# A change to a kernel

A Trainium2 kernel in Tile. Each change is traced through the code before it is run; then its result is given, and at the end why.

## The inputs

From the reference program:

~~~python
D_MODEL = 1024
BATCH = 1
SEQ = 512
DEPTH = 1
R_HEADS = 8
R_HEAD_DIM = 64
R_WIDTH = R_HEADS * R_HEAD_DIM
DECAY_LORA = 64
ICLR_LORA = 64
GATE_LORA = 160
LNX_EPS = 64e-5
R_COLS = 3 * R_WIDTH + DECAY_LORA + ICLR_LORA + GATE_LORA
N_Q_HEADS = 8
N_KV_HEADS = 2
GQA = N_Q_HEADS // N_KV_HEADS
HEAD_DIM = 64
N_WIDTH = N_Q_HEADS * HEAD_DIM
KV_WIDTH = N_KV_HEADS * HEAD_DIM
N_COLS = N_WIDTH + 6 * KV_WIDTH + 3 * N_Q_HEADS
CMP_BLOCK = 32
CMP_STRIDE = 16
CMP_HIDDEN = 256
SEL_BLOCK = 64
SEL_TOPK = 16
WINDOW = 512
Q_BLOCK = 128
ROPE_THETA = 500000.0
ROT_DIM = HEAD_DIM // 4
IN_COLS = R_COLS + N_COLS
MIX_WIDTH = R_WIDTH + N_WIDTH
D_FF = ((8 * D_MODEL + 3 * 256 - 1) // (3 * 256)) * 256
NORM_EPS = 1e-6
MASK = -1e30
FORCE = 1e6
kernel_name = "hymba_rwkv7_nsa_hybrid_layer"
~~~

The reference program's inputs, by name, type and shape:

~~~text
x: float32 [1, 512, 1024]
positions: int32 [1, 512]
norm_mix: float32 [1, 1024]
w_in: float32 [1, 1024, 3128]
mu_shift: float32 [1, 1824]
w0: float32 [1, 512]
w2: float32 [1, 64, 512]
a0: float32 [1, 512]
a2: float32 [1, 64, 512]
g2: float32 [1, 160, 512]
k_k: float32 [1, 512]
k_a: float32 [1, 512]
r_k: float32 [1, 8, 64]
lnx_w: float32 [1, 512]
lnx_b: float32 [1, 512]
pe_k: float32 [1, 32, 64]
wk1: float32 [1, 2048, 256]
bk1: float32 [1, 256]
wk2: float32 [1, 256, 64]
pe_v: float32 [1, 32, 64]
wv1: float32 [1, 2048, 256]
bv1: float32 [1, 256]
wv2: float32 [1, 256, 64]
w_out: float32 [1, 1024, 1024]
norm_ffn: float32 [1, 1024]
w_gate: float32 [1, 1024, 2816]
w_up: float32 [1, 1024, 2816]
w_down: float32 [1, 2816, 1024]
norm_final: float32 [1024]
~~~

## The kernel

This version passes the check below.

~~~python
import math
from contextlib import ExitStack
import concourse.bass as bass
import concourse.tile as tile
from concourse import mybir
from concourse._compat import with_exitstack
F32 = mybir.dt.float32
F32R = mybir.dt.float32r
BF16 = mybir.dt.bfloat16
I32 = mybir.dt.int32
AF = mybir.ActivationFunctionType
OP = mybir.AluOpType
AX = mybir.AxisListType
PSUM = bass.MemoryType.PSUM
S, D = 512, 1024
NT, KB = S // 128, D // 128
RW, NW = 512, 512
RCOLS, INC = 1824, 3128
DFF = 2816
HD = 64
NCH = S // 64
EPS, LNX_EPS = 1e-6, 64e-5
MASK = -1e30
DECAY = math.exp(-0.5)
INV_FREQ = [1.0, 0.1939227432012558, 0.03760603070259094, 0.007292664609849453, 0.0014142135623842478,
            0.00027424818836152554, 5.3182957344688475e-05, 1.0313385246263351e-05]
TWO_PI = 6.283185
def turn_parts(n, bits=12):
    from fractions import Fraction
    pi = Fraction(314159265358979323846264338327950288419716939937510582097494459, 10 ** 62)
    rest, parts, unit = 1 / (2 * pi), [], Fraction(1, 2 ** 14)
    for _ in range(n):
        q = int(rest / unit)
        parts.append(float(q * unit))
        rest -= q * unit
        unit /= 2 ** bits
    return parts
@with_exitstack
def hybrid_layer(ctx: ExitStack, tc: tile.TileContext, x, positions, norm_mix, w_in, mu_shift, w0, w2, a0, a2,
                 g2, k_k, k_a, r_k, lnx_w, lnx_b, pe_k, wk1, bk1, wk2, pe_v, wv1, bv1, wv2, w_out, norm_ffn,
                 w_gate, w_up, w_down, norm_final, out):
    nc = tc.nc
    PE, DVE, ACT, POOL = nc.tensor, nc.vector, nc.scalar, nc.gpsimd
    sb = ctx.enter_context(tc.tile_pool(name="sb", bufs=1))
    pp = ctx.enter_context(tc.tile_pool(name="pp", bufs=1, space=PSUM))
    PS_BUFS = {"ra": 2, "rb": 1, "pj": 2, "s": 2, "o": 1}
    def ps(tag, shape=(128, 512), dtype=F32):
        return pp.tile(list(shape), dtype, name="ps_" + tag, tag=tag, bufs=PS_BUFS[tag])
    SB_BUFS = {"L": 4, "b8": 6, "t4": 3, "t2": 3, "wraw": 2, "whi": 2, "wlo": 2}
    def st(shape, tag, bufs=1, dtype=F32):
        return sb.tile(list(shape), dtype, name=tag, tag=tag, bufs=SB_BUFS.get(tag, bufs))
    xf = x.rearrange("b s d -> (b s) d")
    of = out.rearrange("b s d -> (b s) d")
    w_in, w_out, w_gate, w_up, w_down = (w.rearrange("l a b -> (l a) b") for w in (w_in, w_out, w_gate, w_up, w_down))
    def bcast_row(v):
        return bass.AP(tensor=v.tensor, offset=v.offset, ap=[[0, 128], [1, D]])
    def load(src, n):
        b = src.shape[0] // 128
        raw = st([128, 2048], "wraw")[:, 0:b * n].rearrange("p (k n) -> p k n", n=n)
        nc.sync.dma_start(raw, src.rearrange("(k p) n -> p k n", p=128))
        return raw
    kvw = RCOLS + NW
    ident = st([128, 128], "ident")
    POOL.memset(ident, 1.0)
    POOL.affine_select(ident, ident, pattern=[[1, 128]], compare_op=OP.is_equal, fill=0.0, base=0, channel_multiplier=-1)
    eps_t = st([128, 3], "eps")
    POOL.memset(eps_t[:, 0:1], EPS)
    POOL.memset(eps_t[:, 1:2], LNX_EPS)
    ACT.activation(eps_t[:, 2:3], eps_t[:, 0:1], AF.Sqrt)
    xt = st([128, NT, D], "L")
    gain = st([128, D], "t4")
    raw0 = st([128, 2048], "wraw").rearrange("p (k n) -> p k n", n=256)
    w0v = w_in[:, kvw:kvw + 256].rearrange("(k p) n -> p k n", p=128)
    nc.sync.dma_start(xt[:, 0], xf[0:128])
    nc.sync.dma_start(gain, bcast_row(norm_mix))
    for k in (0, 4):
        nc.sync.dma_start(raw0[:, k:k + 4], w0v[:, k:k + 4])
    for t in range(1, NT):
        nc.sync.dma_start(xt[:, t], xf[t * 128:(t + 1) * 128])
    raw1 = load(w_in[:, 1536:1792], 256)
    scr = st([128, 520], "t2")
    rows, per, posf4 = scr[0:64, 0:128], scr[0:32, 128:256], scr[0:4, 256:384]
    posi = scr[0:4, 384:512].bitcast(I32)
    POOL.memset(rows, 0.0)
    row0 = {}
    at = 0
    for name, v, n in (("mu", mu_shift, 14), ("w0", w0, 4), ("a0", a0, 4), ("k_k", k_k, 4), ("k_a", k_a, 4),
                       ("r_k", r_k, 4), ("lnx_w", lnx_w, 4), ("lnx_b", lnx_b, 4), ("bk1", bk1, 2), ("bv1", bv1, 2)):
        row0[name] = at
        nc.sync.dma_start(rows[at:at + n, :], bass.AP(tensor=v.tensor, offset=v.offset, ap=[[128, n], [1, 128]]))
        at += n
        if name == "mu":
            nc.sync.dma_start(rows[at:at + 1, 0:32], bass.AP(tensor=v.tensor, offset=v.offset + 1792, ap=[[32, 1], [1, 32]]))
            at += 1
    nc.sync.dma_start(posi, positions.rearrange("b (t p) -> (b t) p", p=128))
    cm = st([128, 1024], "t4")
    wc2 = cm[:, 0:256].rearrange("p (a u d) -> p a u d", a=2, u=2)
    posci = st([64, 1], "posci", dtype=I32)
    POOL.memset(posci, 0)
    for g in range(2):
        nc.sync.dma_start(posci[g * 32:g * 32 + 31], bass.AP(tensor=positions.tensor, offset=positions.offset + 31,
                                                               ap=[[16, 31], [1, 1]]))
    for a, w in enumerate((pe_k, pe_v)):
        nc.sync.dma_start(per[a * 16:(a + 1) * 16], w.rearrange("l (j q) d -> (l j) (q d)", q=2))
    lora = st([128, RW], "lora")
    nc.sync.dma_start(lora[0:64], w2.rearrange("l a b -> (l a) b"))
    nc.sync.dma_start(lora[64:128], a2.rearrange("l a b -> (l a) b"))
    g2m = g2.rearrange("l a b -> (l a) b")
    g2a = st([128, RW], "g2a")
    g2b = st([32, RW], "g2b")
    nc.sync.dma_start(g2a, g2m[0:128])
    nc.sync.dma_start(g2b, g2m[128:160])
    for a, w in enumerate((wk2, wv2)):
        nc.sync.dma_start(wc2[:, a], w.rearrange("l (u p) d -> p (l u) d", p=128))
    def split(src, hi, lo, pool=False):
        if pool:
            POOL.tensor_copy(hi, src)
        else:
            ACT.activation(hi, src, AF.Copy)
        (POOL if pool else DVE).tensor_sub(lo, src, hi.bitcast(F32))
    def parts(raw, tags=("whi", "wlo"), pool=False):
        b, n = raw.shape[1:]
        hi, lo = (st([128, 2048], tag, 2, F32R) for tag in tags)
        v = [t[:, 0:b * n].rearrange("p (k n) -> p k n", n=n) for t in (hi, lo)]
        with tc.high_priority():
            for k in range(0, b, max(b // 2, 1)):
                e = k + max(b // 2, 1)
                split(raw[:, k:e], v[0][:, k:e], v[1][:, k:e], pool)
        return v
    def weights(src, n):
        return parts(load(src, n))
    def mm3(o, lh, ll, rh, rl, start, stop):
        PE.matmul(o, lh, rh, start=start, stop=False)
        PE.matmul(o, lh, rl, start=False, stop=False)
        PE.matmul(o, ll, rh, start=False, stop=stop)
    def rstd_of(src):
        junk = st([128, D], "t2", dtype=BF16)
        ss = st([128, 4], "ss", 4)
        ACT.activation(junk, src, AF.Square, accum_out=ss[:, 0:1])
        ACT.activation(ss[:, 1:2], ss[:, 0:1], AF.Sqrt, scale=1.0 / D, bias=eps_t[:, 0:1])
        DVE.reciprocal(ss[:, 2:3], ss[:, 1:2])
        return ss[:, 2:3]
    def norm_transposed(src, gain, hT, lT):
        xn2 = st([128, 2, D], "b8")
        for t in range(NT):
            s = src(t)
            r = rstd_of(s)
            xn = xn2[:, t % 2]
            DVE.scalar_tensor_tensor(xn, s, r, gain, op0=OP.mult, op1=OP.mult)
            for k0 in range(0, KB, 4):
                p = ps("s")
                for k in range(4):
                    PE.transpose(p[:, k * 128:(k + 1) * 128], xn[:, (k0 + k) * 128:(k0 + k + 1) * 128], ident)
                pv = p.rearrange("p (k n) -> p k n", n=128)
                sl = slice(t * 128, (t + 1) * 128)
                split(pv, hT[:, k0:k0 + 4, sl], lT[:, k0:k0 + 4, sl])
            yield
    turn = [0]
    def pj():
        turn[0] += 1
        return ps(("pj", "ra")[turn[0] % 2])
    def proj_tile(w, c0, m=128):
        p = pj()
        for k in range(KB):
            mm3(p[0:m], w[0][:, k, c0:c0 + m], w[1][:, k, c0:c0 + m], xh[:, k], xl[:, k], k == 0, k == KB - 1)
        return p
    def proj_tok(w, t):
        n = w[0].shape[2]
        p = pj()
        sl = slice(t * 128, (t + 1) * 128)
        for k in range(KB):
            mm3(p[:, 0:n], xh[:, k, sl], xl[:, k, sl], w[0][:, k], w[1][:, k], k == 0, k == KB - 1)
        return p[:, 0:n]
    def mix(p, j, o, m=128):
        tm = st([128, S + 1], "t2")
        DVE.memset(tm[0:m, 0:1], 0.0)
        ACT.activation(tm[0:m, 1:S + 1], p[0:m], AF.Copy, scale=cs[0:m, j:j + 1])
        DVE.scalar_tensor_tensor(o, p[0:m], omu[0:m, j:j + 1], tm[0:m, 0:S], op0=OP.mult, op1=OP.add)
    def rotate(o, src, tab):
        m, tt, n = src.shape[0:3]
        ACT.activation(o[:, :, :, 16:64], src[:, :, :, 16:64], AF.Copy)
        ta, tb = (st([128, 8, 16], "rot", 2)[0:m, 0:tt * n].rearrange("p (t n) d -> p t n d", t=tt) for _ in range(2))
        cosv, sinv = (v[:, :, None, :].to_broadcast([m, tt, n, 16]) for v in tab)
        DVE.tensor_mul(ta, src[:, :, :, 0:16], cosv)
        for a in (0, 8):
            DVE.tensor_mul(tb[:, :, :, a:a + 8], src[:, :, :, 8 - a:16 - a], sinv[:, :, :, a:a + 8])
        POOL.tensor_add(o[:, :, :, 0:16], ta, tb)
    def ch(v):
        return v.rearrange("p (c t) -> p c t", t=64)
    identb = st([128, 128], "identb", dtype=BF16)
    DVE.tensor_copy(identb, ident)
    ident2 = st([128, 64], "ident2")
    DVE.tensor_add(ident2, ident[:, 0:64], ident[:, 64:128])
    ones2 = st([128, 128], "ones2")
    POOL.memset(ones2, 0.0)
    POOL.memset(ones2[0:64, 0:64], 1.0)
    POOL.memset(ones2[64:128, 64:128], 1.0)
    negb = st([128, 128], "negb", dtype=BF16)
    POOL.memset(negb, 0.0)
    POOL.affine_select(negb, negb, pattern=[[-1, 128]], compare_op=OP.is_ge, fill=MASK, base=0, channel_multiplier=1)
    amask = st([128, 2, 64], "amask")
    POOL.memset(amask, 1.0)
    for c in range(2):
        h = amask[c * 64:(c + 1) * 64]
        POOL.affine_select(h[:, 0], h[:, 0], pattern=[[1, 64]], compare_op=OP.is_gt, fill=0.0, base=0, channel_multiplier=-1)
        POOL.affine_select(h[:, 1], h[:, 1], pattern=[[1, 64]], compare_op=OP.is_ge, fill=0.0, base=0, channel_multiplier=-1)
    smask = st([128, S], "smask")
    POOL.memset(smask, 1.0)
    POOL.memset(smask.rearrange("p (c t) -> p c t", t=64)[:, :, 0], 0.0)
    cvalid = st([128, NT, 32], "cvalid")
    POOL.memset(cvalid, 1.0)
    POOL.affine_select(cvalid, cvalid, pattern=[[128, NT], [-16, 32]], compare_op=OP.is_ge, fill=0.0, base=-31, channel_multiplier=1)
    POOL.memset(cvalid[:, :, 31], 0.0)
    cneg = st([128, NT, 32], "cneg")
    DVE.tensor_scalar(cneg, cvalid, -MASK, MASK, op0=OP.mult, op1=OP.add)
    hidT = cm[:, 256:512].rearrange("p (a u n) -> p a u n", a=2, u=2)
    epair = cm[:, 512:640].rearrange("p (q n) -> p q n", q=2)
    hs = cm[:, 672:928]
    pet = cm[:, 640:672].rearrange("p (a j) -> p a j", a=2)
    POOL.memset(epair, 1.0)
    for p in range(2):
        POOL.affine_select(epair[:, p], epair[:, p], pattern=[[-2, 64]], compare_op=OP.is_equal, fill=0.0, base=-p, channel_multiplier=1)
    xh = st([128, KB, S], "L", dtype=F32R)
    xl = st([128, KB, S], "L", dtype=F32R)
    norm = norm_transposed(lambda t: xt[:, t], gain, xh, xl)
    ctok = st([128, NT, 4, 64], "t4")
    for t in range(NT):
        next(norm)
        if t == 0:
            w0p = parts(raw0)
        ACT.activation(ctok[:, t].rearrange("p h d -> p (h d)"), proj_tok(w0p, t), AF.Copy)
    w1p = parts(raw1)
    pt = ps("s")
    PE.transpose(pt[:, 0:64], rows, ident[0:64, 0:64])
    cs = st([128, 64], "cs")
    DVE.tensor_copy(cs, pt[:, 0:64])
    PE.transpose(pt[:, 64:96], per, ident[0:32, 0:32])
    DVE.tensor_copy(cm[:, 640:672], pt[:, 64:96])
    def col(name, i):
        return cs[:, row0[name] + i:row0[name] + i + 1]
    nb1 = st([128, 4], "nb1")
    DVE.tensor_scalar(nb1, cs[:, row0["bk1"]:row0["bk1"] + 4], -1.0, None, op0=OP.mult)
    omu = st([128, 15], "omu")
    DVE.tensor_scalar(omu, cs[:, 0:15], -1.0, 1.0, op0=OP.mult, op1=OP.add)
    oka = st([128, 4], "oka")
    DVE.tensor_scalar(oka, cs[:, row0["k_a"]:row0["k_a"] + 4], -1.0, 1.0, op0=OP.mult, op1=OP.add)
    POOL.tensor_copy(posf4, posi)
    rsc = st([128, 13, 40], "t2")
    rsc = [rsc[:, i].rearrange("p (t f) -> p t f", f=8) for i in range(13)]
    ang = rsc[0]
    pos = st([128, 5], "pos")
    POOL.memset(pos, 0.0)
    pt = ps("s")
    PE.transpose(pt[:, 96:100], posf4, ident[0:4, 0:4])
    DVE.tensor_copy(pos[:, 0:4], pt[:, 96:100])
    POOL.tensor_copy(pos[0:64, 4:5], posci)
    invf = rsc[10][:, 0]
    for j, f in enumerate(INV_FREQ):
        POOL.memset(invf[:, j:j + 1], f)
    DVE.tensor_tensor(ang, pos[:, :, None].to_broadcast([128, 5, 8]), invf[:, None, :].to_broadcast([128, 5, 8]), op=OP.mult)
    hi_, lo_, y_, z_, acc, t_ = rsc[1:7]
    DVE.tensor_scalar(y_, ang, 4097.0, None, op0=OP.mult)
    DVE.tensor_sub(z_, y_, ang)
    DVE.tensor_sub(hi_, y_, z_)
    DVE.tensor_sub(lo_, ang, hi_)
    DVE.memset(acc, 0.0)
    def mod(v, magic):
        DVE.tensor_scalar(z_, v, magic, None, op0=OP.add)
        DVE.tensor_scalar(t_, z_, -magic, None, op0=OP.add)
        DVE.tensor_sub(v, v, t_)
    ONE = 1.5 * 2.0 ** 23
    for a in (hi_, lo_):
        for n, p in enumerate(turn_parts(5)):
            DVE.tensor_scalar(y_, a, p, None, op0=OP.mult)
            if n == 0:
                mod(y_, 1.5 * 2.0 ** 35)
            mod(y_, ONE)
            DVE.tensor_add(acc, acc, y_)
    mod(acc, ONE)
    cosf, sp, cp = rsc[7:10]
    DVE.tensor_scalar(cosf, acc, 0.25, None, op0=OP.add)
    mod(cosf, ONE)
    rope = st([128, 2, 5, 16], "rope")
    ACT.activation(sp, acc, AF.Sin, scale=TWO_PI)
    ACT.activation(cp, cosf, AF.Sin, scale=TWO_PI)
    for o in (0, 8):
        POOL.tensor_copy(rope[:, 0, :, o:o + 8], cp)
    POOL.tensor_scalar(rope[:, 1, :, 0:8], sp, -1.0, None, op0=OP.mult)
    POOL.tensor_copy(rope[:, 1, :, 8:16], sp)
    xk = st([128, 2, 2, 256], "t4")
    for a in range(2):
        p = ps("s", (128, 2, 256))
        for t in range(NT):
            for g in range(2):
                for q in range(2):
                    PE.matmul(p[q * 64:q * 64 + 64, g, t * 64:t * 64 + 64], ctok[:, t, a * 2 + g], epair[:, q], start=True, stop=True)
        ACT.activation(xk[:, a], p, AF.Copy)
    T = {"xk": xk}
    def job_lat(w):
        wa = st([128, S], "t2")
        mix(proj_tile(w, 0), 12, wa)
        gl = st([128, S], "gl")
        mix(proj_tile(w, 128), 13, gl)
        ACT.activation(wa[0:64], wa[0:64], AF.Tanh)
        sig = st([128, 4, S], "b8")
        ah = st([128, 4, S], "b8")
        for o, b, q in ((ah, "a0", 64), (sig, "w0", 0)):
            for i in range(4):
                p = ps("s")
                PE.matmul(p, lora[q:q + 64, i * 128:(i + 1) * 128], wa[q:q + 64], start=True, stop=True)
                ACT.activation(o[:, i], p, AF.Sigmoid, bias=col(b, i))
        ACT.activation(gl, gl, AF.Sigmoid)
        for i in range(4):
            DVE.tensor_tensor_scan(sig[:, i], smask, sig[:, i], 0.0, OP.mult, OP.add)
        T.update(cum=sig, ah=ah, gl=gl)
    def job_tail(w):
        p = proj_tile(w, 0, 56)
        gt = st([56, S], "gt")
        mix(p, 14, gt[0:32], 32)
        ACT.activation(gt[0:32], gt[0:32], AF.Sigmoid)
        ACT.activation(gt[32:56], p[32:56], AF.Sigmoid)
        gates = st([128, NT, 24], "gates")
        p = ps("o")
        for t in range(NT):
            PE.transpose(p[:, t * 64:t * 64 + 56], gt[:, t * 128:(t + 1) * 128], ident[0:56, 0:56])
        DVE.tensor_copy(gates, p[:, 0:256].rearrange("p (t c) -> p t c", c=64)[:, :, 32:56])
        T.update(gt=gt, gates=gates)
        ep = st([128, 4, NCH, 65], "kB")
        POOL.memset(ep[:, :, :, 0], 1.0)
        em = st([128, 4, S], "b8")
        ACT.activation(ep[:, :, :, 1:65], T["cum"].rearrange("p i (c t) -> p i c t", t=64), AF.Exp, scale=-DECAY)
        ACT.activation(em, T["cum"], AF.Exp, scale=DECAY)
        dend = st([128, 4, NCH], "dend")
        DVE.tensor_copy(dend, ep[:, :, :, 64])
        T.update(ep=ep, em=em, dend=dend)
    def rsqrt(o, x):
        y, b = (st([128, 16], "rs", 3)[:, 0:x.shape[1]] for _ in range(2))
        DVE.tensor_scalar(b.bitcast(I32), x.bitcast(I32), 1, None, op0=OP.logical_shift_right)
        DVE.tensor_scalar(y.bitcast(I32), b.bitcast(I32), -1.0, 1597463007.0, op0=OP.mult, op1=OP.add)
        for n in range(4):
            DVE.tensor_mul(b, x, y)
            DVE.scalar_tensor_tensor(b, b, -0.5, y, op0=OP.mult, op1=OP.mult)
            DVE.scalar_tensor_tensor(o if n == 3 else y, b, 1.5, y, op0=OP.add, op1=OP.mult)
    def job_k(half):
        def f(w):
            if "rar" not in T:
                T["rar"] = st([128, 4, 2, S], "L")
            if half == 0:
                T["tb"] = st([128, 4, 2, S], "L")
                T["rk"] = st([128, 4, S], "b8")
                T["rb"] = st([128, 4, S], "b8")
            ep, em, ah, rk = T["ep"], T["em"], T["ah"], T["rk"]
            kx, sq, kn, tk = (T["tb"][:, n] for n in range(4))
            pair = slice(half * 2, half * 2 + 2)
            pr = ps("s", (128, 2, NT, 2))
            for j in range(2):
                i = half * 2 + j
                mix(proj_tile(w, j * 128), 4 + i, kx[:, j])
                ACT.activation(sq[:, j], kx[:, j], AF.Square, scale=col("k_k", i))
                for t in range(NT):
                    PE.matmul(pr[:, j, t], sq[:, j, t * 128:t * 128 + 128], ones2[:, 0:128:64], start=True, stop=True)
            rn = st([128, 16], "rn", 2)
            DVE.tensor_scalar(rn, pr.rearrange("p j t q -> p (j t q)"), 1e-24, None, op0=OP.max)
            rsqrt(rn, rn)
            rx = sq.rearrange("p j (t q d) -> p (j t q) d", t=NT, q=2)
            ACT.activation(rx, rn[:, :, None].to_broadcast([128, 4 * NT, 64]), AF.Copy)
            for j in range(2):
                i = half * 2 + j
                p = ps("s")
                for t in range(NT):
                    PE.transpose(p[:, t * 128:t * 128 + 128], sq[:, j, t * 128:t * 128 + 128], ident)
                DVE.scalar_tensor_tensor(kn[:, j], kx[:, j], col("k_k", i), p, op0=OP.mult, op1=OP.mult)
                POOL.tensor_scalar(tk[:, j], ah[:, i], col("k_a", i), oka[:, i:i + 1], op0=OP.mult, op1=OP.add)
                DVE.tensor_mul(ch(T["rar"][:, i, 0]), ch(kn[:, j]), ep[:, i, :, 0:64])
            bt = sq
            DVE.scalar_tensor_tensor(bt, kn, -1.0, ah[:, pair], op0=OP.mult, op1=OP.mult)
            DVE.tensor_mul(T["rb"][:, pair], bt, em[:, pair])
            POOL.tensor_mul(tk, tk, kx)
            POOL.tensor_mul(rk[:, pair], tk, em[:, pair])
        return f
    def job_r(half):
        def f(w):
            if "rar" not in T:
                T["rar"] = st([128, 4, 2, S], "L")
            for j in range(2):
                i = half * 2 + j
                rx = st([128, S], "t2")
                mix(proj_tile(w, j * 128), i, rx)
                DVE.tensor_mul(ch(T["rar"][:, i, 1]), ch(rx), T["ep"][:, i, :, 1:65])
        return f
    def inner(a):
        rar, rb, abc = T["rar"], T["rb"], T["abc"]
        for t in range(NT):
            for par in range(2):
                p = ps("s", (128, 4, 64))
                q = slice(par * 64, par * 64 + 64)
                for i in range(4):
                    for c in range(2):
                        s0 = t * 128 + c * 64
                        PE.matmul(p[c * 64:c * 64 + 64, i], rb[q, i, s0:s0 + 64], rar[q, i, a, s0:s0 + 64], start=True, stop=True)
                DVE.tensor_mul(abc[:, t, :, a].rearrange("p (i q) s -> p i q s", q=2)[:, :, par], p,
                               amask[:, None, a].to_broadcast([128, 4, 64]))
    def solve():
        abc = T["abc"] = st([128, NT, 8, 2, 64], "L")
        inner(0)
        blk = st([128, 32, 32], "t4")
        for q in range(4):
            nc.sync.dma_start(dblk[32 * q:32 * q + 32].rearrange("m s t -> s m t"),
                              abc[32 * q:32 * q + 32].rearrange("p t h a s -> p (t h) a s")[:, :, 0, 32 * (q % 2):32 * (q % 2) + 32])
        nc.sync.dma_start(blk, dblk)
        T["blk"] = blk
    def solve2():
        blk = T["blk"]
        inv = st([128, 32, 32], "t4")
        POOL.memset(inv, 0.0)
        invd = inv.rearrange("p a b -> p (a b)")
        POOL.memset(bass.AP(tensor=invd.tensor, offset=invd.offset, ap=[list(invd.ap[0]), [33, 32]]), 1.0)
        tsol = st([128, 256], "t2")
        for s in range(31):
            n = 31 - s
            tv = tsol[:, 0:(s + 1) * n].rearrange("p (a b) -> p a b", b=n)
            POOL.tensor_mul(tv, inv[:, 0:s + 1, s:s + 1].to_broadcast([128, s + 1, n]),
                           blk[:, s:s + 1, s + 1:32].to_broadcast([128, s + 1, n]))
            POOL.tensor_add(inv[:, 0:s + 1, s + 1:32], inv[:, 0:s + 1, s + 1:32], tv)
        nc.sync.dma_start(dinv, inv)
    def solve4():
        ab = T["abc"][:, :, :, 0]
        for q in range(4):
            o = 32 * (q % 2)
            nc.sync.dma_start(ab[32 * q:32 * q + 32, :, :, o:o + 32].rearrange("p t h s -> p (t h) s"),
                              dinv[32 * q:32 * q + 32].rearrange("m r s -> r m s"))
        for t0 in (0, 2):
            yv = st([128, 2, 8, 32], "t2")
            p = ps("s", (128, 2, 8, 32))
            for c in range(2):
                DVE.transpose(yv[c * 64:c * 64 + 32].rearrange("p t h s -> p (t h) s"),
                              ab[c * 64:c * 64 + 32, t0:t0 + 2, :, 0:32].rearrange("p t h s -> p (t h) s"))
            lo_, hi_ = ((slice(o, o + 32), slice(o + 64, o + 96)) for o in (0, 32))
            for t in range(2):
                for h in range(8):
                    for l, u in zip(lo_, hi_):
                        PE.matmul(p[u, t, h], ab[l, t0 + t, h, 32:64], yv[l, t, h], start=True, stop=True)
            for u in hi_:
                ACT.activation(yv[u], p[u], AF.Copy)
            for t in range(2):
                for h in range(8):
                    for l, u in zip(lo_, hi_):
                        PE.matmul(p[l, t, h], yv[u, t, h], ab[u, t0 + t, h, 32:64], start=True, stop=True)
            for l in lo_:
                DVE.tensor_copy(ab[l, t0:t0 + 2, :, 32:64], p[l])
    def solve3():
        rb = T["rb"]
        inner(1)
        for i in range(4):
            POOL.tensor_mul(ch(rb[:, i]), ch(rb[:, i]), T["dend"][:, i, :, None].to_broadcast([128, NCH, 64]))
    def job_v(half):
        def f(w):
            if half == 0:
                T["rv"] = st([128, 4, S], "b8")
            for j in range(2):
                i = half * 2 + j
                mix(proj_tile(w, j * 128), 8 + i, T["rv"][:, i])
        return f
    def job_vt(w):
        vp = st([128, 2, 1024], "b8")
        T["vtok"] = vp[:, 0].rearrange("p (t b g d) -> p t b g d", t=NT, b=2, g=2)
        T["pg"] = vp[:, 1].rearrange("p (c a i d) -> p c a i d", c=2, a=2, i=4)
        for t in range(NT):
            p = proj_tok(w, t).rearrange("p (b g d) -> p b g d", b=2, g=2)
            rotate(T["vtok"][:, t], p, (rope[:, 0, t:t + 1].to_broadcast([128, 2, 16]), rope[:, 1, t:t + 1].to_broadcast([128, 2, 16])))
    def to_tokens(w, j, scale=1.0):
        p = proj_tile(w, j * 128)
        xs = st([128, S], "t2")
        ACT.activation(xs, p, AF.Copy, scale=scale)
        p = ps("pj")
        for t in range(NT):
            PE.transpose(p[:, t * 128:t * 128 + 128], xs[:, t * 128:t * 128 + 128], ident)
        return p.rearrange("p (t h d) -> p t h d", t=NT, h=2)
    def job_ks(w):
        kB = st([128, 2, 2, S], "kB", dtype=F32R)
        ks = st([128, 4, S], "b8", dtype=F32R)
        kA = st([128, 2, 2, S], "b8", dtype=F32R)
        kd = ks[:, 0:2].rearrange("p x (t a d) -> p (x t) a d", a=2, d=64).rearrange("p (g t) a d -> p g t a d", g=2)
        kl = ks[:, 2].rearrange("p (t g d) -> p t g d", t=NT, g=2)
        kr = ks[:, 3].bitcast(F32).rearrange("p (t g d) -> p t g d", t=NT, g=2)
        for b in range(2):
            rotate(kr, to_tokens(w, b), (rope[:, 0, 0:4], rope[:, 1, 0:4]))
            for a in range(2):
                ACT.activation(kd[:, :, :, a].rearrange("p g t d -> p t g d"), kr, AF.Copy)
            DVE.tensor_sub(kl, kr, kd[:, :, :, 0].rearrange("p g t d -> p t g d").bitcast(F32))
            for g in range(3):
                p = ps("s")
                for t in range(NT):
                    v = kd[:, g, t].rearrange("p a d -> p (a d)") if g < 2 else kl[:, t].rearrange("p g d -> p (g d)")
                    PE.transpose(p[:, t * 128:t * 128 + 128], v.bitcast(F32), ident)
                if g < 2:
                    ACT.activation(kA[:, b, g], p, AF.Copy)
                else:
                    for o in range(2):
                        ACT.activation(kB[o * 64:o * 64 + 64, b, o], p[o * 64:o * 64 + 64], AF.Copy)
                        DVE.tensor_copy(kB[64 - o * 64:128 - o * 64, b, o], p[o * 64:o * 64 + 64])
        T.update(kA=kA, kB=kB)
    def job_qs(half):
        def f(w):
            if half == 0:
                T["qtok"] = st([128, NT, 8, 64], "b8")
            for j in range(2):
                i = half * 2 + j
                rotate(T["qtok"][:, :, 2 * i:2 * i + 2], to_tokens(w, j, 0.125), (rope[:, 0, 0:4], rope[:, 1, 0:4]))
        return f
    def job_cmp1(a, half):
        def f(w):
            if half == 0:
                T["ph"] = ps("o")
            win = st([128, 8, 2, 2, 32], "t4", dtype=F32R)
            wf = st([128, 8, 2, 31], "t2")
            POOL.memset(win.bitcast(F32)[:, :, :, :, 31], 0.0)
            x0 = T["xk"][:, a, :, half * 8:half * 8 + 1]
            xv = bass.AP(tensor=x0.tensor, offset=x0.offset, ap=[list(x0.ap[0]), [1, 8], [256, 2], [8, 31]])
            DVE.tensor_add(wf, xv, pet[:, a, half * 8:half * 8 + 8, None, None].to_broadcast([128, 8, 2, 31]))
            ACT.activation(win[:, :, 0, :, 0:31], wf, AF.Copy)
            DVE.tensor_sub(win[:, :, 1, :, 0:31], wf, win[:, :, 0, :, 0:31].bitcast(F32))
            for j in range(8):
                for x in range(2):
                    PE.matmul(T["ph"][:, 0:256], win[:, j].rearrange("p x g n -> p (x g n)"), w[x][:, j],
                              start=half + j + x == 0, stop=half * 8 + j + x == 16)
            if half == 1:
                ACT.activation(hs, T["ph"][:, 0:256], AF.Copy)
        return f
    def hidden(a, b1):
        for u in range(2):
            p = ps("s")
            PE.matmul(p[:, 0:64], hs[:, u * 128:u * 128 + 128], ident2, start=True, stop=True)
            sg = st([128, 64], "rot", 2)
            ACT.activation(sg, p[:, 0:64], AF.Exp, scale=-1.0, bias=nb1[:, a * 2 + u:a * 2 + u + 1])
            DVE.tensor_scalar(sg, sg, 1.0, None, op0=OP.add)
            DVE.reciprocal(sg, sg)
            DVE.scalar_tensor_tensor(hidT[:, a, u], p[:, 0:64], col(b1, u), sg, op0=OP.add, op1=OP.mult)
    def compressed():
        p = ps("s")
        for u in range(2):
            PE.matmul(p[0:64, 0:64], hidT[:, 0, u], wc2[:, 0, u], start=u == 0, stop=u == 1)
        kct = st([64, 1, 1, 64], "t2")
        rotate(kct, p[0:64, None, None, 0:64], (rope[0:64, 0, 4:5], rope[0:64, 1, 4:5]))
        kct = kct[:, 0]
        vcb = st([128, 2, 4, 64], "lora")
        POOL.memset(vcb, 0.0)
        for g in range(2):
            p = ps("s")
            rp = st([128, 2, 4, 32], "t2")
            ACT.activation(rp, hidT[:, 1, :, None, g * 32:g * 32 + 32].to_broadcast([128, 2, 4, 32]), AF.Copy)
            for u in range(2):
                PE.matmul(p[:, 0:64], rp[:, u].rearrange("p a n -> p (a n)"), wc2[:, 1, u], start=u == 0, stop=u == 1)
            for h in range(4):
                DVE.tensor_copy(vcb[h * 32:h * 32 + 32, g, h], p[h * 32:h * 32 + 32, 0:64])
        kcA = st([128, 2, 2, 32], "kcA", dtype=F32R)
        kc2 = st([64, 4, 64], "t2", dtype=F32R)
        for a in range(2):
            ACT.activation(kc2[:, a], kct[:, 0], AF.Copy)
        for a in range(2):
            DVE.tensor_sub(kc2[:, 2 + a], kct[:, 0], kc2[:, 0].bitcast(F32))
        p = ps("s")
        for a in range(2):
            PE.transpose(p[:, a * 64:a * 64 + 64], kc2[:, 2 * a:2 * a + 2].rearrange("p a d -> p (a d)").bitcast(F32), ident[0:64, 0:64])
        kcA0 = st([128, 64], "rot", 2)
        POOL.memset(kcA0, 0.0)
        ACT.activation(kcA[:, :, 0], p[:, 0:64].rearrange("p (g n) -> p g n", g=2), AF.Copy)
        DVE.tensor_copy(kcA[:, :, 1], kcA0.rearrange("p (g n) -> p g n", g=2))
        for g in range(2):
            gs = slice(g * 64, g * 64 + 64)
            ACT.activation(kcA[gs, g, 1], p[gs, 64 + g * 32:96 + g * 32], AF.Copy)
        T.update(vcb=vcb, kcA=kcA)
    dr = ctx.enter_context(tc.tile_pool(name="dr", bufs=1, space=bass.MemoryType.DRAM))
    dblk = dr.tile([128, 32, 32], F32, name="dblk")
    dinv = dr.tile([128, 32, 32], F32, name="dinv")
    def cols(c0, n=256):
        return lambda: load(w_in[:, c0:c0 + n], n)
    def load_tail():
        raw = st([128, 2048], "wraw")[:, 0:448].rearrange("p (k n) -> p k n", n=56)
        nc.sync.dma_start(raw[:, :, 0:32], w_in[:, 1792:1824].rearrange("(k p) n -> p k n", p=128))
        nc.sync.dma_start(raw[:, :, 32:56], w_in[:, 3104:3128].rearrange("(k p) n -> p k n", p=128))
        return raw
    def cmp_jobs(w1, a):
        m = w1.rearrange("l a b -> (l a) b")
        return [(lambda h=h: load(m[h * 1024:h * 1024 + 1024], 256), job_cmp1(a, h)) for h in range(2)]
    def load_kv(c):
        raw = st([128, 2048], "wraw").rearrange("p (k n) -> p k n", n=256)
        for b in range(2):
            c0 = kvw + 256 + c + 256 * b
            nc.sync.dma_start(raw[:, :, b * 128:b * 128 + 128], w_in[:, c0:c0 + 128].rearrange("(k p) n -> p k n", p=128))
        return raw
    mk, mv = cmp_jobs(wk1, 0), cmp_jobs(wv1, 1)
    def then(job, *fs):
        return job[0], lambda w: [f(w) if f is job[1] else f() for f in (job[1],) + fs]
    hk, hv = lambda: hidden(0, "bk1"), lambda: hidden(1, "bv1")
    jobs = [(None, job_lat), (load_tail, job_tail), (cols(1024), job_v(0)), mk[0], (cols(1280), job_v(1)), mk[1],
            then((cols(512), job_k(0)), hk), mv[0], (cols(768), job_k(1)), then(mv[1], solve, hv),
            then((cols(0), job_r(0)), compressed, solve2), then((cols(256), job_r(1)), solve3), (lambda: load_kv(128), job_vt),
            (lambda: load_kv(0), job_ks), (cols(RCOLS), job_qs(0)), (cols(RCOLS + 256), job_qs(1))]
    raws, w = [jobs[1][0]()], w1p
    for n, (_, f) in enumerate(jobs):
        if n + 2 < len(jobs):
            raws.append(jobs[n + 2][0]())
        wn = parts(raws.pop(0)) if raws else None
        f(w)
        w = wn
    solve4()
    rar, abc, rb, rk_, rv, dend, gl, gt = (T[n] for n in ("rar", "abc", "rb", "rk", "rv", "dend", "gl", "gt"))
    akd = st([128, 8, 2, 128], "whi")
    rbx = st([128, 2, 8, 128], "wlo")
    rbd, ybd = rbx[:, 0], rbx[:, 1]
    az = st([128, 8, 128], "t4")
    qt2 = st([128, 1024], "t4")
    sk, rh = (qt2[:, 512 * i:512 * i + 512].rearrange("p (i s) -> p i s", i=4) for i in range(2))
    wuv = st([128, 2048], "wraw")
    WU = wuv[:, 0:1024].rearrange("p (h n) -> p h n", h=8)
    vt, bt = (wuv[:, 1024 + 512 * i:1536 + 512 * i].rearrange("p (h n) -> p h n", h=8) for i in range(2))
    kt = st([128, 8, 64], "kt2")
    mst = st([128, 2, 4, 64], "smask")
    pg = T["pg"]
    for z in (akd, rbx):
        POOL.memset(z, 0.0)
    PQ = [(i, par, 2 * i + par, slice(par * 64, par * 64 + 64)) for i in range(4) for par in range(2)]
    def stage_a(t):
        tl = slice(t * 128, t * 128 + 128)
        for c in range(2):
            cr = slice(c * 64, c * 64 + 64)
            ACT.activation(rbd[cr, :, cr], abc[cr, t, :, 1], AF.Copy)
            ACT.activation(ybd[cr, :, cr], abc[cr, t, :, 0], AF.Copy)
        for par in range(2):
            p = ps("ra", (128, 4, 128))
            q = slice(par * 64, par * 64 + 64)
            for i in range(4):
                for c in range(2):
                    s0 = t * 128 + c * 64
                    PE.matmul(p[c * 64:c * 64 + 64, i], rk_[q, i, s0:s0 + 64], rar[q, i, :, s0:s0 + 64], start=True, stop=True)
            for c in range(2):
                cr = slice(c * 64, c * 64 + 64)
                DVE.tensor_mul(akd.rearrange("p (i q) a s -> p i q a s", q=2)[cr, :, par, :, cr], p[cr].rearrange("p i (a s) -> p i a s", a=2),
                               amask[cr, None].to_broadcast([64, 4, 2, 64]))
        dv = dend[:, :, 2 * t:2 * t + 2, None].to_broadcast([128, 4, 2, 64])
        DVE.tensor_mul(sk.rearrange("p i (c s) -> p i c s", c=2), rk_[:, :, tl].rearrange("p i (c s) -> p i c s", c=2), dv)
        for src, o in ((rar[:, :, 0, tl], az[:, :, 0:64]), (rv[:, :, tl], vt), (rb[:, :, tl], bt), (sk, kt)):
            p = ps("ra", (128, 4, 128))
            for i in range(4):
                PE.transpose(p[:, i], src[:, i], ident)
            pv = p.rearrange("p i (q d) -> p (i q) d", q=2)
            if o is vt:
                vs = st([128, 8], "vs", 2)
                DVE.tensor_reduce(vs, pv, axis=AX.X, op=OP.add)
                DVE.scalar_tensor_tensor(o, vs[:, :, None].to_broadcast([128, 8, 64]), -1.0 / 64, pv, op0=OP.mult, op1=OP.add)
            else:
                ACT.activation(o, pv, AF.Copy)
        p = ps("ra", (128, 8, 64))
        for h in range(8):
            PE.matmul(p[:, h], akd[:, h, 0], vt[:, h], start=True, stop=True)
        ACT.activation(az[:, :, 64:128], p, AF.Copy)
        for h0 in (0, 4):
            p = ps("ra", (128, 4, 128))
            for h in range(4):
                PE.matmul(p[:, h], ybd[:, h0 + h], az[:, h0 + h], start=True, stop=True)
            if h0:
                DVE.tensor_copy(WU[:, h0:h0 + 4], p)
            else:
                ACT.activation(WU[:, h0:h0 + 4], p, AF.Copy)
        p = ps("ra", (128, 4, 128))
        for h in range(8):
            i, q = h // 2, slice((h % 2) * 64, (h % 2) * 64 + 64)
            PE.matmul(p[q, i], WU[:, h, 0:64], rbd[:, h], start=True, stop=True)
        DVE.tensor_add(rh, p, rar[:, :, 1, tl])
        p = ps("ra", (128, 4, 128))
        for i0 in range(0, 8, 2):
            for i, _, h, q in PQ[i0:i0 + 2]:
                PE.matmul(p[q, i], vt[:, h], akd[:, h, 1], start=True, stop=False)
            for i, _, h, q in PQ[i0:i0 + 2]:
                PE.matmul(p[q, i], WU[:, h, 64:128], rbd[:, h], start=False, stop=True)
        ACT.activation(rar[:, :, 0, tl], p, AF.Copy)
        for c in range(2):
            cg = 2 * t + c
            cr = slice(c * 64, c * 64 + 64)
            p = ps("ra", (128, 2, 4, 64))
            for i0 in range(0, 8, 2):
                for i, _, h, q in PQ[i0:i0 + 2]:
                    PE.matmul(p[q, 0, i], WU[cr, h, 0:64], bt[cr, h], start=True, stop=True)
                for i, _, h, q in PQ[i0:i0 + 2]:
                    PE.matmul(p[q, 1, i], bt[cr, h], WU[cr, h, 64:128], start=True, stop=False)
                for i, _, h, q in PQ[i0:i0 + 2]:
                    PE.matmul(p[q, 1, i], kt[cr, h], vt[cr, h], start=False, stop=True)
            phi, gam = pg[:, c, 0], pg[:, c, 1]
            POOL.tensor_mul(phi, ident2[:, None, :].to_broadcast([128, 4, 64]), dend[:, :, cg:cg + 1].to_broadcast([128, 4, 64]))
            DVE.tensor_add(phi, phi, p[:, 0])
            ACT.activation(gam, p[:, 1], AF.Copy)
    def stage_b(t, M):
        ys = rar[:, :, 0, t * 128:t * 128 + 128]
        for c in range(2):
            cg = 2 * t + c
            cr = slice(c * 64, c * 64 + 64)
            phi, gam = pg[:, c, 0], pg[:, c, 1]
            if M is None:
                M = mst[:, 0]
                ACT.activation(M, gam, AF.Copy)
                continue
            Mn = mst[:, cg % 2]
            p = ps("rb", (128, 2, 4, 64))
            for i, par, h, q in PQ:
                PE.matmul(p[q, 0, i], phi[q, i], M[q, i], start=True, stop=True)
            for i, par, h, q in PQ:
                PE.matmul(p[q, 1, i], M[q, i], rh[q, i, cr], start=True, stop=True)
            DVE.tensor_add(Mn, p[:, 0], gam)
            DVE.tensor_add(ys[:, :, cr], p[:, 1], ys[:, :, cr])
            M = Mn
        return M
    def stage_c(t):
        tl = slice(t * 128, t * 128 + 128)
        ys = rar[:, :, 0, tl]
        tmp = abc[:, t, 0:4].rearrange("p h a s -> p h (a s)")
        ACT.activation(tmp, ys, AF.Square)
        p = ps("rb", (128, 4, 2))
        for i in range(4):
            PE.matmul(p[:, i], tmp[:, i], ones2[:, 0:128:64], start=True, stop=True)
        rn = st([128, 16], "rn", 2)[:, 0:8]
        DVE.tensor_scalar(rn, p.rearrange("p i q -> p (i q)"), 1.0 / 64, LNX_EPS, op0=OP.mult, op1=OP.add)
        rsqrt(rn, rn)
        p = ps("rb", (128, 4, 128))
        ACT.activation(tmp.rearrange("p i (q d) -> p (i q) d", q=2), rn[:, :, None].to_broadcast([128, 8, 64]), AF.Copy)
        for i in range(4):
            PE.transpose(p[:, i], tmp[:, i], ident)
        yc = ys
        DVE.tensor_mul(yc, ys, p)
        for i in range(4):
            DVE.scalar_tensor_tensor(tmp[:, i], rar[:, i, 1, tl], col("r_k", i), rk_[:, i, tl], op0=OP.mult, op1=OP.mult)
        p = ps("rb", (128, 4, 128))
        PE.matmul(p, ones2, tmp, start=True, stop=True)
        DVE.tensor_mul(tmp, p, rv[:, :, tl])
        def cb(name):
            return cs[:, row0[name]:row0[name] + 4, None].to_broadcast([128, 4, 128])
        DVE.tensor_mul(yc, yc, cb("lnx_w"))
        POOL.tensor_add(tmp, tmp, cb("lnx_b"))
        DVE.tensor_add(yc, yc, tmp)
        p = ps("rb", (128, 4, 128))
        for i in range(4):
            PE.matmul(p[:, i], g2a[:, i * 128:i * 128 + 128], gl[:, tl], start=True, stop=False)
            PE.matmul(p[:, i], g2b[:, i * 128:i * 128 + 128], gt[0:32, tl], start=False, stop=True)
        DVE.tensor_mul(yc, yc, p)
    M = None
    for t in range(NT):
        stage_a(t)
        if t > 0:
            stage_c(t - 1)
        M = stage_b(t, M)
    stage_c(NT - 1)
    qtok, vtok, gates, kA, kB, kcA, vcb = (T[n] for n in ("qtok", "vtok", "gates", "kA", "kB", "kcA", "vcb"))
    qT = st([128, 8, S], "L", dtype=F32R)
    q2r = st([128, 2, 8, 2, 64], "wlo", 2, F32R)
    prr = st([128, 4, S], "whi")
    for t in range(NT):
        q2 = q2r[:, t % 2]
        for g in range(2):
            hs = slice(g * 4, g * 4 + 4)
            ACT.activation(q2[:, hs, g], qtok[:, t, hs], AF.Copy)
            DVE.tensor_sub(q2[:, hs, 1 - g], qtok[:, t, hs], q2[:, hs, g].bitcast(F32))
            p = ps("s", (128, 4, 128))
            for h in range(4):
                PE.transpose(p[:, h], q2[:, g * 4 + h].rearrange("p a d -> p (a d)").bitcast(F32), ident)
            ACT.activation(qT[:, hs, t * 128:t * 128 + 128], p, AF.Copy)
    ptr = [st([128, 2, NT, 2, 128], tag) for tag in ("wraw", "wlo")]
    yn = st([128, 4, S], "b8")
    nu = 0
    zerob = st([128, 128], "zerob", dtype=BF16)
    POOL.memset(zerob, 0.0)
    for t in range(NT):
        n = (t + 1) * 128
        ql = slice(t * 128, t * 128 + 128)
        gv = gates[:, t].rearrange("p (h b) -> p b h", b=3)
        po = ps("o", (128, 4, 128))
        PE.matmul(po, zerob, identb[:, None, :].to_broadcast([128, 4, 128]), start=True, stop=False)
        pc = ps("s", (128, 8, 2, 32))
        for h in range(8):
            PE.matmul(pc[:, h], qT[:, h, ql], kcA[:, h // 4].rearrange("p a n -> p (a n)"), start=True, stop=True)
        sc = st([128, 8, 32], "t2")
        mx = st([128, 8], "mx", 2)
        den = st([128, 8], "den", 2)
        DVE.tensor_add(sc, pc[:, :, 0], cneg[:, t, None, :].to_broadcast([128, 8, 32]))
        DVE.tensor_add(sc, pc[:, :, 1], sc)
        DVE.tensor_reduce(mx, sc, axis=AX.X, op=OP.max)
        DVE.tensor_sub(sc, sc, mx[:, :, None].to_broadcast([128, 8, 32]))
        ACT.activation(sc, sc, AF.Exp)
        DVE.tensor_reduce(den, sc, axis=AX.X, op=OP.add)
        DVE.reciprocal(den, den)
        DVE.tensor_mul(den, den, gv[:, 0])
        POOL.tensor_mul(sc, sc, cvalid[:, t, None, :].to_broadcast([128, 8, 32]))
        DVE.tensor_mul(sc, sc, den[:, :, None].to_broadcast([128, 8, 32]))
        p = ps("pj", (128, 2, 128))
        for g in range(2):
            PE.transpose(p[:, g], sc[:, g * 4:g * 4 + 4].rearrange("p h n -> p (h n)"), ident)
        pcT = st([128, 2, 128], "t2")
        ACT.activation(pcT, p, AF.Copy)
        for i in range(4):
            PE.matmul(po[:, i], vcb[:, i // 2, i % 2 * 2:i % 2 * 2 + 2].rearrange("p h d -> p (h d)"), pcT[:, i // 2], start=False, stop=False)
        for b, g in ((b, g) for b in (1, 2) for g in range(2)):
            pTs = ptr[nu % 2]
            nu += 1
            for x in range(4):
                h = g * 4 + x
                pS = ps("s")
                PE.matmul(pS[:, 0:n], qT[:, h, ql], kA[:, b - 1, g, 0:n], start=True, stop=False)
                PE.matmul(pS[:, 0:n], qT[:, h, ql], kB[:, b - 1, g, 0:n], start=False, stop=False)
                PE.matmul(pS[:, t * 128:n], identb, negb, start=False, stop=True)
                m = st([128, 3], "m", 8)
                DVE.tensor_reduce(m[:, 0:1], pS[:, 0:n], axis=AX.X, op=OP.max, negate=True)
                pr = prr[:, x]
                ACT.activation(pr[:, 0:n], pS[:, 0:n], AF.Exp, bias=m[:, 0:1], accum_out=m[:, 1:2])
                DVE.reciprocal(m[:, 2:3], m[:, 1:2])
                POOL.tensor_scalar(pr[:, 0:n], pr[:, 0:n], m[:, 2:3], gv[:, b, h:h + 1], op0=OP.mult, op1=OP.mult)
                pT = ps("pj", (128, NT, 128))
                for j in range(t + 1):
                    PE.transpose(pT[:, j], pr[:, j * 128:j * 128 + 128], ident)
                if x % 2:
                    DVE.tensor_copy(pTs[:, x % 2, 0:t + 1, x // 2], pT[:, 0:t + 1])
                else:
                    ACT.activation(pTs[:, x % 2, 0:t + 1, x // 2], pT[:, 0:t + 1], AF.Copy)
            for j in range(t + 1):
                for par in range(2):
                    q = slice(par * 64, par * 64 + 64)
                    PE.matmul(po[q, 2 * g:2 * g + 2], vtok[:, j, b - 1, g], pTs[:, par, j], start=False, stop=False)
        PE.matmul(po, zerob, identb[:, None, :].to_broadcast([128, 4, 128]), start=False, stop=True)
        ACT.activation(yn[:, :, ql], po, AF.Copy)
    x2 = st([128, NT, D], "L")
    nc.sync.dma_start(x2, xf.rearrange("(t p) d -> p t d", p=128))
    gain2 = st([128, D], "t4")
    nc.sync.dma_start(gain2, bcast_row(norm_ffn))
    ORDER = ["s", "s", "pj", "pj", "ra", "ra", "o", "rb"]
    def accumulate(hi, lo, w, blocks, ahead=None):
        banks = [ps(o) for o in ORDER]
        ws = {}
        def run(ks, t):
            for f in range(2):
                for k in ks:
                    a, b = hi(k, t), lo(k, t)
                    wh, wl = (v[:, k % 2, f * 512:f * 512 + 512] for v in ws[k // 2])
                    mm3(banks[t * 2 + f], a, b, wh, wl, k == 0, k == blocks - 1)
        for n in range(blocks // 2):
            ws[n] = weights(w[n * 256:n * 256 + 256], D)
            if n < blocks // 2 - 2:
                for t in range(NT):
                    run((2 * n, 2 * n + 1), t)
        if ahead:
            ahead()
        for t in range(NT):
            run(range(blocks - 4, blocks), t)
            yield t, banks[2 * t:2 * t + 2]
    def jit(src):
        ring = st([128, 4, 2, S], "L", dtype=F32R)
        done = {}
        def part(j):
            def f(k, t):
                if k not in done:
                    done[k] = ring[:, k % 4]
                    split(src(k), done[k][:, 0], done[k][:, 1])
                return done[k][:, j, t * 128:t * 128 + 128]
            return f
        return part(0), part(1)
    def gate_up(f0):
        return [load(w[:, f0 * 128:f0 * 128 + 256], 256) for w in (w_gate, w_up)]
    first = []
    def ahead():
        first.extend(parts(r, ("b8", "b8")) for r in gate_up(0))
    fh = st([128, KB, S], "L", dtype=F32R)
    fl = st([128, KB, S], "L", dtype=F32R)
    norm = norm_transposed(lambda t: x2[:, t], gain2, fh, fl)
    for t, banks in accumulate(*jit(lambda k: rar[:, k, 0] if k < 4 else yn[:, k % 4]), w_out, 8, ahead):
        for f in range(2):
            sl = slice(f * 512, f * 512 + 512)
            DVE.tensor_add(x2[:, t, sl], banks[f], x2[:, t, sl])
        next(norm)
    NF = DFF // 128
    hid = []
    for f in range(0, NF, 4):
        h4 = st([128, 4, S], "b8")
        hid += [h4[:, i] for i in range(4)]
    for f0 in range(0, NF, 2):
        gu = [parts(r, pool=f0 == 2) for r in gate_up(f0)] if f0 else first
        pgu = [[ps("pj"), ps("ra")] for _ in range(2)]
        cuts = [slice(0, 512)] if f0 else [slice(0, 256), slice(256, 512)]
        for c, j in ((c, j) for c in cuts for j in range(2)):
            js = slice(j * 128, j * 128 + 128)
            for (wh, wl), p in zip(gu, pgu[j]):
                for k in range(KB):
                    mm3(p[:, c], wh[:, k, js], wl[:, k, js], fh[:, k, c], fl[:, k, c], k == 0, k == KB - 1)
            if c is cuts[-1]:
                sg = st([128, S], "t2")
                ACT.activation(sg, pgu[j][0], AF.Silu)
                DVE.tensor_mul(hid[f0 + j], sg, pgu[j][1])
    gain3 = st([128, D], "t4")
    nc.sync.dma_start(gain3, bcast_row(norm_final))
    o2 = st([128, 2, D], "b8")
    for t, banks in accumulate(*jit(lambda k: hid[k]), w_down, NF):
        xo, o = x2[:, t], o2[:, t % 2]
        rows = of[t * 128:(t + 1) * 128]
        if t < NT - 1:
            for f in range(2):
                sl = slice(f * 512, f * 512 + 512)
                DVE.tensor_add(xo[:, sl], banks[f], xo[:, sl])
            r = rstd_of(xo)
            DVE.scalar_tensor_tensor(o, xo, r, gain3, op0=OP.mult, op1=OP.mult)
            nc.sync.dma_start(rows, o)
            continue
        junk = st([128, D], "t2", dtype=BF16)
        ss = st([128, 4], "ss", 4)
        lo_, hi_ = slice(0, 512), slice(512, 1024)
        DVE.tensor_add(xo[:, lo_], banks[0], xo[:, lo_])
        ACT.activation(junk[:, lo_], xo[:, lo_], AF.Square, accum_out=ss[:, 0:1])
        DVE.tensor_scalar(ss[:, 0:1], ss[:, 0:1], 1.0 / D, EPS, op0=OP.mult, op1=OP.add)
        DVE.tensor_mul(o[:, lo_], xo[:, lo_], gain3[:, lo_])
        DVE.tensor_add(xo[:, hi_], banks[1], xo[:, hi_])
        ACT.activation(junk[:, hi_], xo[:, hi_], AF.Square, accum_out=ss[:, 1:2])
        ACT.activation(ss[:, 2:3], ss[:, 1:2], AF.Sqrt, scale=1.0 / D, bias=ss[:, 0:1])
        DVE.reciprocal(ss[:, 3:4], ss[:, 2:3])
        DVE.scalar_tensor_tensor(o[:, hi_], xo[:, hi_], ss[:, 3:4], gain3[:, hi_], op0=OP.mult, op1=OP.mult)
        ACT.activation(o[:, lo_], o[:, lo_], AF.Copy, scale=ss[:, 3:4])
        for sl in (hi_, lo_):
            nc.sync.dma_start(rows[:, sl], o[:, sl])
_INS = ['x', 'positions', 'norm_mix', 'w_in', 'mu_shift', 'w0', 'w2', 'a0', 'a2', 'g2', 'k_k', 'k_a', 'r_k', 'lnx_w',
        'lnx_b', 'pe_k', 'wk1', 'bk1', 'wk2', 'pe_v', 'wv1', 'bv1', 'wv2', 'w_out', 'norm_ffn', 'w_gate', 'w_up',
        'w_down', 'norm_final']
def kernel(**inputs):
    import numpy as _np
    import concourse.bacc as _bacc
    import concourse.tile as _tile
    from concourse import mybir as _mybir
    from concourse.bass_utils import run_bass_kernel_spmd as _run
    nc = _bacc.Bacc("TRN2", target_bir_lowering=False, num_devices=1)
    arrays, args = {}, []
    for name in _INS:
        a = _np.ascontiguousarray(inputs[name])
        arrays[f"in_{name}_dram"] = a
        args.append(nc.dram_tensor(f"in_{name}_dram", a.shape, _mybir.dt.from_np(a.dtype), kind="ExternalInput").ap())
    args.append(nc.dram_tensor("out_0_dram", (1, S, D), F32, kind="ExternalOutput").ap())
    with _tile.TileContext(nc, schedule_with_timeline_sim=True) as tc:
        hybrid_layer(tc, *args)
    r = _run(nc, [arrays], core_ids=[0])
    return r.results[0]["out_0_dram"]
~~~

## The check

Each version is built for the chip and then run in the instruction-level simulator with its race detector on. The run must end, and the outputs must be finite and agree with the reference within bounds. A version can fail by a data race, a semaphore race, a deadlock, NaN or inf, wrong values, a read of memory that it has not written, or a refusal by the build. The simulator fills memory that was never written with NaN and refuses most reads of bytes that still belong to an earlier tile. Tile gives a tile its slot at its first write; tiles of one tag take their slots in the order in which the code first writes them, while other ready work may be reordered; a deadlock over slots is found when the kernel is built.

## Change 1, to the kernel above

~~~diff
--- before.py
+++ after.py
@@ -593,10 +593,7 @@
     def then(job, *fs):
         return job[0], lambda w: [f(w) if f is job[1] else f() for f in (job[1],) + fs]
     hk, hv = lambda: hidden(0, "bk1"), lambda: hidden(1, "bv1")
-    jobs = [(None, job_lat), (load_tail, job_tail), (cols(1024), job_v(0)), mk[0], (cols(1280), job_v(1)), mk[1],
-            then((cols(512), job_k(0)), hk), mv[0], (cols(768), job_k(1)), then(mv[1], solve, hv),
-            then((cols(0), job_r(0)), compressed, solve2), then((cols(256), job_r(1)), solve3), (lambda: load_kv(128), job_vt),
-            (lambda: load_kv(0), job_ks), (cols(RCOLS), job_qs(0)), (cols(RCOLS + 256), job_qs(1))]
+    jobs = [(None, job_lat), (load_tail, job_tail), (cols(1024), job_v(0)), (cols(512), job_k(0)), mk[0], then((cols(768), job_k(1)), solve), mk[1], then((cols(1280), job_v(1)), solve2, hk), mv[0], then(mv[1], hv), then((cols(0), job_r(0)), compressed), then((cols(256), job_r(1)), solve3), (lambda: load_kv(128), job_vt), (lambda: load_kv(0), job_ks), (cols(RCOLS), job_qs(0)), (cols(RCOLS + 256), job_qs(1))]
     raws, w = [jobs[1][0]()], w1p
     for n, (_, f) in enumerate(jobs):
         if n + 2 < len(jobs):
@@ -619,7 +616,7 @@
     mst = st([128, 2, 4, 64], "smask")
     pg = T["pg"]
     for z in (akd, rbx):
-        POOL.memset(z, 0.0)
+        DVE.memset(z, 0.0)
     PQ = [(i, par, 2 * i + par, slice(par * 64, par * 64 + 64)) for i in range(4) for par in range(2)]
     def stage_a(t):
         tl = slice(t * 128, t * 128 + 128)
~~~

### Trace

1. The hunks, in order.
- Hunk one rewrites `jobs`. New order: lat, tail, v0, k0, mk0, k1+`solve`, mk1, v1+`solve2`+`hk`, mv0, mv1+`hv`, r0+`compressed`, r1+`solve3`, vt, ks, qs0, qs1. It touches tags `L`, `b8`, `t4`, `t2`, the weight rings, PSUM tags `s` and `o`, the slice `hs`, and DRAM `dblk`/`dinv`.
- Hunk two moves the zeroing of `akd` (`whi`) and `rbx` (`wlo`) from POOL to DVE.

2. Data for `solve`. It calls `inner(0)`, which reads `rb[q, i, ...]` and `rar[q, i, 0, ...]` for i = 0..3. `job_k(0)` writes i = 0, 1 and `job_k(1)` writes i = 2, 3. `then((cols(768), job_k(1)), solve)` runs `solve` after both, so every byte read has been written.

3. Tag `L`, 4 slots: `xt`, `xh`, `xl`, `rar`, `tb`, `abc`. `tb` takes the slot of `xt`, whose last read is in the first norm. `abc` needs `tb` released, and the last use of `tb` is in `job_k(1)`, just before `solve`. The order of first writes is unchanged, so this closes.

4. Tag `b8`, 6 slots: `xn2`, `sig`, `ah`, `em`, `rv`, `rk`, `rb`. `rb` takes the slot of `xn2`. `rv` is first written by `job_v(0)`, still before k0, and `job_v(1)` only fills i = 2, 3 later. `vp` takes the slot of `sig`, dead after `job_tail`. This tag holds.

5. PSUM `o`, 1 slot. `T["ph"] = ps("o")` in mk0 is held until mk1 copies it to `hs`. Does anything between them ask for `o`? k1 uses `pj`/`ra` and `s`, and `inner(0)` uses `s`. No request comes. The `gates` tile on `o` ended in `job_tail`.

6. Slice `hs`. mk1 writes it, `hk` reads it in the v1 job, and mv1 rewrites it before `hv` reads. `hk` precedes mv1, so the first hidden values are not overwritten.

7. Tag `t4`, `"t4": 3`. First writes up to the jobs: `gain`, `cm`, `ctok`, `xk`. `gain` ends with the norm and its slot can go to `xk`; `ctok` ends with the `epair` matmuls. Two tiles stay live:
- `cm` holds `wc2`, `hidT`, `hs` and `pet`. `compressed` reads `hidT` and `wc2`, in the r0 job.
- `xk` is read by `x0 = T["xk"][:, a, ...]` in all four cmp jobs, the last being mv1.
So only one slot is left to circulate before mv1.

8. The old order through that slot: win(mk0), win(mk1), win(mv0), win(mv1), then `blk`. By then `xk` is finished, so two slots circulate, and `inv` can be live beside `blk` and `cm`. The count is exactly 3.

9. The new order: win(mk0), `blk`, win(mk1), `inv`, win(mv0), win(mv1).
- win(mk0) takes the third slot; its matmuls finish and release it.
- `nc.sync.dma_start(blk, dblk)` in `solve` is the first write of `blk`. Holders are now `cm`, `xk`, `blk`: three of three.
- mk1 next does `win = st([128, 8, 2, 2, 32], "t4", dtype=F32R)`, with `POOL.memset(win.bitcast(F32)[:, :, :, :, 31], 0.0)` as first write. It needs a release.

10. Can any holder be released first?
- `blk` is read only in `solve2`, by `POOL.tensor_mul(tv, inv[...], blk[...])` for s = 0, 1 and on to 30. Trip s = 0 already reads `inv`, which `POOL.memset(inv, 0.0)` must write first. `inv` is also `t4`, comes after win(mk1) in first-write order, and would need a fourth slot itself.
- `xk` is released after mv1, whose win follows win(mk1) and `inv` in the tag.
- `cm` is released after `compressed`, which needs `hidT` from `hv`, hence mv1's matmuls.
Each release lies behind win(mk1).

11. Could reordering of ready work help? Moving `solve2` ahead of mk1 would pass `inv` over win(mk1) within one tag, which the slot order forbids, and `inv` would still find `cm`, `xk` and `blk` holding everything. Delaying `blk` behind win(mk1) breaks the same order. The cycle is on every schedule.

12. Remaining places. `then` compares `f is job[1]`, so `solve2` and `hk` each run once after v1. Weight loads follow the list two jobs ahead through the same two-slot `wraw` ring, each popped by the matching `parts`. In hunk two, `akd` and `rbx` are float32 SBUF tiles and VectorE may memset SBUF; Tile orders the later diagonal copies behind it. No fault there.

13. Weighing. The data dependencies of the reordered jobs hold, and the memset move is sound. `solve` between mk0 and mk1 parks `blk` in the only circulating `t4` slot while `cm` and `xk` hold the other two, and win(mk1) waits for a release that sits behind itself. The forecast is a slot deadlock found while the kernel is built, before any value is computed.

Verdict before the run: it deadlocks (chance of passing: 3 in 100).

### Result

The version deadlocked.

~~~text
DeadlockException: Deadlock detected!
Tile whi_1244 (needed by I-1246, InstActivation from kernel.py::119) is waiting for a slot of tag 'whi' (without tag= or offset=, a tile's tag is its name) of pool 'sb' (bufs=2); all of that tag's slots are held by whi_1097, whi_863.
Tile wraw_1273 (needed by I-1274, InstDMACopy from kernel.py::60) is waiting for a slot of tag 'wraw' (without tag= or offset=, a tile's tag is its name) of pool 'sb' (bufs=2); all of that tag's slots are held by wraw_1095, wraw_1242.
Tile t4_1072 (needed by I-1074, InstMemset from kernel.py::517) is waiting for a slot of tag 't4' (without tag= or offset=, a tile's tag is its name) of pool 'sb' (bufs=3); all of that tag's slots are held by t4_1058, t4_445, t4_94.
If the tiles on a line above must be live at the same time, raise bufs= for their tag or give some of them another tag.
  line 936, in kernel: with _tile.TileContext(nc, schedule_with_timeline_sim=True) as tc:
~~~

## Trying a fix

Steps 9 and 10 found this fault. Line 517 is the memset of win(mk1), t4_1072. Holders t4_1058, t4_445 and t4_94 are `blk`, `xk` and `cm`, matching bufs=3. The whi and wraw lines are weights queued behind it. `blk` needs a slot outside `t4`.

~~~diff
--- before.py
+++ after.py
@@ -404,5 +404,5 @@
         abc = T["abc"] = st([128, NT, 8, 2, 64], "L")
         inner(0)
-        blk = st([128, 32, 32], "t4")
+        blk = st([128, 32, 32], "b8")
         for q in range(4):
             nc.sync.dma_start(dblk[32 * q:32 * q + 32].rearrange("m s t -> s m t"),
~~~

win(mk1) gets the third `t4` slot, then `inv`, then win(mv0), each released by earlier work. In `b8`, `rv`, `rk` and `rb` stay live; `sig`, `ah` and `em` are dead by `solve`, so `blk` makes four of six. `vp` and `ks` take the other two, and `kA` follows `blk` after `solve2`. The 4 KiB tile fits the 8 KiB slot, adding no space. A hidden slot cycle remains the small risk. Chance of passing: 90 in 100.

The patched version passed the check.

The patched version passed, so the deadlock is gone in the build and the simulator; it was not run on a chip. The patch cures the fault and keeps the job order. With `blk` in `b8`, `kA` can need the slot that `blk` frees after `solve2`. `inv` still circulates in `t4`, so `win` of mv0 waits for the DMA of `inv` into `dinv`; `inv` could move too, which no run tried. No run tested `DVE.memset(z, 0.0)` alone.

## Why change 1 failed

A tag's slots go out in first-write order, which the check states, so once the tag is full a new tile needs one holder whose last use does not lie behind its own first write. Before the change all four `win` tiles stood ahead of `blk` and `inv`. Each `win` freed the circulating slot for the next, and `xk` was finished before `inv` was needed beside `blk` and `cm`.

On a chip. The build stops while the instructions are being ordered, so no program exists and nothing reaches a chip.

The trace in hindsight. The forecast was right. Steps 7 to 10 decided it, and the pass with only `blk` moved out of `t4` bears them out.

Step 3, "`tb` takes the slot of `xt`", is false: `mix(..., kx[:, j])` writes `tb` before the first write of `rar`. The writes run `xt`, `xh`, `xl`, `tb`, `rar`, so `tb` takes the fourth slot and `rar` the one of `xt`.

Step 4, "`rb` takes the slot of `xn2`", is false: the order is `xn2`, `ah`, `sig`, `em`, `rv`, `rb`, `rk`, since `DVE.tensor_mul(T["rb"][:, pair], ...)` is written before the first write to `rk`. `rb` is sixth and takes the last unused slot; the seventh, `rk`, is the first that needs a released one. Neither slip touches `t4`, and the count of live `b8` tiles, on which the patch rests, stays the same.

The patched version keeps `DVE.memset(z, 0.0)` and passed with it, which agrees with step 12.

To carry over. When jobs that share a small slot tag are reordered, list the tag's tiles in first-write order with each one's last reader, and check at every new first write that a slot is free or that some holder can be released without passing through that write.
